# A change to a kernel

A Trainium2 kernel in raw Bass. Each change is traced through the code before it is run; then its result is given, and at the end why.

## The inputs

From the reference program:

~~~python
D_MODEL = 1024
BATCH = 1
SEQ = 256
DEPTH = 1
DEC_BATCH = 8
DEC_SEQ = 4
PAST_LEN = 2048
PAGE_SIZE = 128
HEAD_DIM = 64
D_MIX = D_MODEL
N_HEADS_A = 6
N_HEADS_B = 6
N_GROUPS_C = 4
D_A = N_HEADS_A * HEAD_DIM
D_B = N_HEADS_B * HEAD_DIM
D_C = D_MIX - D_A - D_B
C_GROUP = D_C // N_GROUPS_C
POOL_WINDOWS = (2, 4, 8, 16)
POOL_BUF = max(POOL_WINDOWS) - 1
CONV_A = 3
CONV_B = 31
D_IN = 3 * D_A + 2 * D_B + D_C
IN_SPLITS = (D_A, 2 * D_A, 3 * D_A, 3 * D_A + D_B, 3 * D_A + 2 * D_B)
N_EXPERTS = 64
TOP_K = 8
N_EXPERT_GROUPS = 8
TOPK_GROUPS = 4
D_EXPERT = 256
D_SHARED = 256
ROUTED_SCALE = 2.5
N_MOD = 6
EPS = 1e-6
kernel_name = 'hybrid_conv_pool_moe_adaln_decode_step'
_drawn_inputs = setup_inputs
def setup_inputs(seed: int = 0) -> dict:
    key = jax.random.key(seed)
    ks = iter(jax.random.split(key, 40))
    def nrm(shape, s):
        return jax.random.normal(next(ks), shape, jnp.float32) * s
    L = DEPTH
    return {
        'x_prompt': nrm((BATCH, SEQ, D_MODEL), 1.0),
        'x_sample': nrm((DEC_BATCH, DEC_SEQ, D_MODEL), 1.0),
        'c_prompt': nrm((BATCH, D_MODEL), 1.0),
        'c_sample': nrm((DEC_BATCH, D_MODEL), 1.0),
        'state_conv_a': nrm((L, DEC_BATCH, CONV_A - 1, D_A), 1.0),
        'state_conv_b': nrm((L, DEC_BATCH, CONV_B - 1, D_B), 1.0),
        'state_pool': nrm((L, DEC_BATCH, POOL_BUF, D_C), 1.0),
        'w_ada': nrm((L, D_MODEL, N_MOD * D_MODEL), 0.5 * D_MODEL ** -0.5),
        'b_ada': nrm((L, N_MOD * D_MODEL), 0.02),
        'norm_mix_g': 1.0 + nrm((L, D_MODEL), 0.02),
        'w_in': nrm((L, D_MODEL, D_IN), D_MODEL ** -0.5),
        'conv_a_w': nrm((L, CONV_A, D_A), CONV_A ** -0.5),
        'conv_b_w': nrm((L, CONV_B, D_B), CONV_B ** -0.5),
        'conv_b_bias': nrm((L, D_B), 0.02),
        'ln_b_g': 1.0 + nrm((L, D_B), 0.02),
        'ln_b_b': nrm((L, D_B), 0.02),
        'pool_w': nrm((L, N_GROUPS_C, C_GROUP, C_GROUP), C_GROUP ** -0.5),
        'pool_scale': 1.0 + nrm((L, D_C), 0.1),
        'w_out': nrm((L, D_MIX, D_MODEL), D_MIX ** -0.5),
        'norm_ffn_g': 1.0 + nrm((L, D_MODEL), 0.02),
        'w_router': nrm((L, D_MODEL, N_EXPERTS), D_MODEL ** -0.5),
        'router_bias': nrm((L, N_EXPERTS), 0.01),
        'w_gate': nrm((L, N_EXPERTS, D_MODEL, D_EXPERT), D_MODEL ** -0.5),
        'w_up': nrm((L, N_EXPERTS, D_MODEL, D_EXPERT), D_MODEL ** -0.5),
        'w_down': nrm((L, N_EXPERTS, D_EXPERT, D_MODEL), D_EXPERT ** -0.5),
        'ws_gate': nrm((L, D_MODEL, D_SHARED), D_MODEL ** -0.5),
        'ws_up': nrm((L, D_MODEL, D_SHARED), D_MODEL ** -0.5),
        'ws_down': nrm((L, D_SHARED, D_MODEL), D_SHARED ** -0.5),
        'final_norm_g': 1.0 + nrm((D_MODEL,), 0.02),
    }
def setup_inputs(seed=0):
    import zlib
    import numpy as np
    out = dict(_drawn_inputs(seed))
    spreads = {}
    factors = {'conv_b_bias': 3.368,
     'ln_b_g': 31.863,
     'ln_b_b': 27.723,
     'final_norm_g': 20.378,
     'pool_scale': 5.577,
     'norm_ffn_g': 3.841,
     'router_bias': 2.67}
    for name, (base, spread) in spreads.items():
        noise = np.random.default_rng([zlib.crc32(name.encode()), seed]).standard_normal(out[name].shape)
        drawn = base * np.exp(spread * noise) if base else spread * noise
        out[name] = __import__('jax').numpy.asarray(drawn.astype(out[name].dtype))
    for name, factor in factors.items():
        out[name] = (out[name] * factor).astype(out[name].dtype)
    return out
~~~

## The kernel

This version passes the check below. Parts that the changes do not touch are left out, as marked.

~~~python
from contextlib import ExitStack
import concourse.bass as bass
from concourse import mybir
F32 = mybir.dt.float32
F32R = mybir.dt.float32r
ALU = mybir.AluOpType
ACT = mybir.ActivationFunctionType
AX_X = mybir.AxisListType.X
P = 128
D = 1024
C = D // P
SEQ, NSEQ, STEPS = 256, 8, 4
NS = NSEQ * STEPS
T = SEQ + NS
TT = 96
NT = T // TT
# ... lines 17 to 23 left out
E, F = 64, 256
GROUPS, TOPG = 8, 4
FC = F // P
# ... lines 27 to 29 left out
CAP = 64
MAXQ = E + T * 8 // CAP
NQ = MAXQ + 4
N_SEQ_ALL = NSEQ + 1
class Jobs:
    def __init__(self):
        self.names, self.bank, self.reader = [], {}, {}
    def add(self, name, bank, reader):
        self.names.append(name)
        self.bank[name], self.reader[name] = bank, reader
    def full(self, name):
# ... lines 41 to 44 left out
    def before(self, name):
# ... lines 46 to 98 left out
def layer(nc, x_prompt, x_sample, c_prompt, c_sample, state_a, state_b, state_p, w_ada, b_ada, norm_mix_g,
          w_in, conv_a_w, conv_b_w, conv_b_bias, ln_b_g, ln_b_b, pool_w, pool_scale, w_out, norm_ffn_g,
          w_router, router_bias, w_gate, w_up, w_down, ws_gate, ws_up, ws_down, final_norm_g,
          y_prompt, y_sample, na_p, nb_p, np_p, na_s, nb_s, np_s):
    J = plan_jobs()
    with ExitStack() as ctx:
        ctx.enter_context(nc.allow_non_contiguous_dma(reason="small vectors and state rows"))
        base = (nc.sbuf_base + 63) // 64 * 64
        def at(kb, name, shape, dt=F32):
            size = 4
            for k in shape[1:]:
                size *= k
            assert base + int(kb * 1024) + size <= nc.sbuf_top, name
            return nc.alloc_sbuf_tensor_at(name, shape, dt, offset=base + int(kb * 1024))
        def sem(name):
            return ctx.enter_context(nc.semaphore(name))
        gu_hi = at(0, "gu_hi", [P, 2, C, 2 * F], F32R)
        gu_lo = at(32, "gu_lo", [P, 2, C, 2 * F], F32R)
# ... lines 117 to 123 stand in the diff
        xT = at(161, "xT", [P, C, T])
        h_hi = at(170, "h_hi", [P, C, T], F32R)
        h_lo = at(179, "h_lo", [P, C, T], F32R)
        hid = at(188, "hid", [P, FC, T])
        hid_hi = at(190.25, "hid_hi", [P, FC, T], F32R)
# ... lines 129 to 141 stand in the diff
        w_out_sb = at(113, "w_out_sb", [P, C, D])
        cat = at(152, "cat", [P, C, T])
# ... lines 144 to 162 left out
        ident = at(196.5, "ident", [P, P])
        ones = at(197, "ones", [P, P])
        rstd = at(197.5, "rstd", [P, T])
        smallv = at(198.75, "smallv", [P, 3, C])
# ... lines 167 to 177 stand in the diff
        pw = at(204.5, "pw", [P, CC, P])
        invc = at(205.5, "invc", [P, CC, KP])
        cT = at(205.625, "cT", [P, C, N_SEQ_ALL])
        iota_i = at(206, "iota_i", [P, KP], mybir.dt.int32)
# ... lines 182 to 187 left out
        c_tok = at(88, "c_tok", [N_SEQ_ALL, D])
        c_sil = at(92, "c_sil", [N_SEQ_ALL, D])
        new_rows = at(170, "new_rows", [NS, 6, DA])
        w_rt = at(188, "w_rt", [P, C, E])
        bias_rt = at(190.25, "bias_rt", [TT, E])
        score = at(199, "score", [TT, NT, E])
        sel = at(199.75, "sel", [TT, NT, E])
        biased = at(203.375, "biased", [TT, NT, E])
        rt_a = at(204.125, "rt_a", [TT, NT, E])
        pair = at(204.875, "pair", [TT, NT * GROUPS, GROUPS])
# ... lines 198 to 202 left out
        before = at(207.375, "before", [TT, TT])
        cum = at(203.375, "cum", [P, E])
        tq_a = at(203.625, "tq_a", [P, E])
        tq_b = at(203.875, "tq_b", [P, E])
# ... lines 207 to 213 stand in the diff
        gu_ps = ctx.enter_context(nc.psum_tensor("gu_ps", [P, 4, 512], F32))
        bank4 = ctx.enter_context(nc.psum_tensor("bank4", [P, 512], F32))
        y_ps = ctx.enter_context(nc.psum_tensor("y_ps", [P, 2 * 512], F32))
        bank7 = ctx.enter_context(nc.psum_tensor("bank7", [P, 512], F32))
        bank = [gu_ps[:, i, :] for i in range(4)] + [bank4[:, :], y_ps[:, 0:512], y_ps[:, 512:], bank7[:, :]]
        def tile(name):
            return bank[J.bank[name]]
# ... lines 221 to 231 left out
        pads, pw_z = sem("pads"), sem("pw_z")
# ... lines 233 to 243 left out
        ln_mean, ln_sq_ready = sem("ln_mean"), sem("ln_sq_ready")
        cat_a, cat_b = sem("cat_a"), sem("cat_b")
# ... lines 246 to 259 stand in the diff
        mid_full = sem("mid_full")
        scat_done, gvec_done = sem("scat_done"), sem("gvec_done")
# ... lines 262 to 264 left out
        y_hi_done, y_lo_done = sem("y_hi_done"), sem("y_lo_done")
        down_full = sem("down_full")
# ... lines 267 to 272 stand in the diff
        def load_flag(eng, row, q):
            return eng.value_load(tab[0:1, row, bass.ds(q, 1)], min_val=0, max_val=E - 1)
        block = ctx.enter_context(nc.Block())
        @block.sync
        def _(sp):
            sp.dma_start(c_tok[0:1, :], c_prompt).then_inc(c_in, 16)
            sp.dma_start(c_tok[1:N_SEQ_ALL, :], c_sample).then_inc(c_in, 16)
            xs = x_sample.rearrange("b t d -> (b t) d")
            sp.dma_start(x_tok[:, 0, :], x_prompt[0, 0:TT, :]).then_inc(x_in, 16)
            sp.dma_start(x_tok[:, 1, :], x_prompt[0, TT:2 * TT, :]).then_inc(x_in, 16)
            sp.dma_start(x_tok[0:SEQ - 2 * TT, 2, :], x_prompt[0, 2 * TT:SEQ, :]).then_inc(x_in, 16)
            sp.dma_start(x_tok[SEQ - 2 * TT:TT, 2, :], xs).then_inc(x_in, 16)
            def load_ada(order, group):
                slot = order % 2
                sp.dma_start(ada[slot][:, :, :],
                             w_ada[0, :, group * D:(group + 1) * D].rearrange("(c p) n -> p c n", p=P)
                             ).then_inc(ada_in[slot], 16)
            load_ada(1, 1)
            sp.wait_ge(psum_full, J.full("hist_p"))
            load_ada(0, 0)
            w_in_v = w_in[0].rearrange("(c p) n -> p c n", p=P)
            for i, (a, b) in enumerate(((3 * DA, 3 * DA + 2 * DB), (0, 3 * DA), (3 * DA + 2 * DB, 3 * DA + 2 * DB + DC))):
                sp.dma_start(w_in_sb[:, :, a:b], w_in_v[:, :, a:b]).then_inc(win_in[i], 16)
            sp.wait_ge(psum_full, J.full("mod1"))
            load_ada(1, 2)
            sp.wait_ge(psum_full, J.full("mod0"))
            load_ada(0, 3)
            sp.wait_ge(psum_full, J.full("mod2"))
            load_ada(1, 4)
            sp.wait_ge(psum_full, J.full("mod3"))
            load_ada(0, 5)
            sp.wait_ge(psum_full, J.full("mod4"))
# ... lines 305 to 332 stand in the diff
            sp.dma_start(yp[TT:2 * TT, :], y_tok[:, 1, :]).then_inc(y_out, 16)
            sp.dma_start(yp[2 * TT:SEQ, :], y_tok[0:SEQ - 2 * TT, 2, :]).then_inc(y_out, 16)
            sp.dma_start(ys, y_tok[SEQ - 2 * TT:TT, 2, :]).then_inc(y_out, 16)
            sp.wait_ge(y_out, 64)
            sp.wait_ge(state_out, 16 * (5 + 3 * NSEQ))
        @block.gpsimd
        def _(pool):
            nc.gpsimd.memset(ident[:, :], 0.0).then_inc(ident_z, 1)
            nc.gpsimd.memset(ones[:, :], 1.0).then_inc(consts, 1)
            pool.wait_ge(ident_z, 1)
            nc.gpsimd.affine_select(out=ident[:, :], in_=ident[:, :], compare_op=ALU.not_equal, fill=1.0, base=0,
                                    pattern=[[-1, P]], channel_multiplier=1).then_inc(consts, 1)
            nc.gpsimd.memset(fold[:, :], 0.0).then_inc(ident_z, 1)
            nc.gpsimd.memset(before[:, :], 1.0).then_inc(ident_z, 1)
            pool.wait_ge(ident_z, 3)
            for i in range(2):
                nc.gpsimd.affine_select(out=fold[:, :], in_=fold[:, :], compare_op=ALU.not_equal, fill=1.0,
                                        base=-i * CAP, pattern=[[-1, CAP]], channel_multiplier=1).then_inc(ident_z, 1)
# ... lines 351 to 357 stand in the diff
            nc.gpsimd.memset(pc[:, :, 0:SP], 0.0).then_inc(pads, 1)
            nc.gpsimd.memset(pw[:, :, :], 0.0).then_inc(pw_z, 1)
            nc.gpsimd.iota(iota_i[:, :], pattern=[[1, KP]], base=1, channel_multiplier=0).then_inc(pads, 1)
            nc.gpsimd.memset(lower[:, :, :], 1.0).then_inc(lowmask, 1)
            pool.wait_ge(lowmask, 1)
            nc.gpsimd.affine_select(out=lower[:, :, :], in_=lower[:, :, :], compare_op=ALU.is_ge, fill=0.0, base=-1,
                                    pattern=[[1, GROUPS], [-1, GROUPS]], channel_multiplier=0).then_inc(lowmask, 1)
            for i, v in enumerate((norm_mix_g[0], norm_ffn_g[0], final_norm_g)):
# ... lines 366 to 380 left out
            pool.wait_ge(pads, 6)
# ... lines 382 to 403 left out
            for buf, first, chunks, start, hist in ((ua, 0, CA, WA, SA), (ub, CA, CB, WB, SB), (pc, CA + CB, CC, WP, SP)):
                nc.gpsimd.tensor_copy(steps[:, first:first + chunks, :].rearrange("p m (b l) -> p m b l", b=NSEQ),
# ... lines 406 to 416 left out
            pool.wait_ge(psum_full, J.full("ln_var"))
            pool.dma_start(w_rt[:, :, :], w_router[0].rearrange("(c p) n -> p c n", p=P)).then_inc(router_in, 16)
            pool.dma_start(bias_rt[:, :], router_bias.broadcast_to([TT, E])).then_inc(router_in, 16)
            def gu_low2(n, slot):
# ... lines 421 to 444 stand in the diff
        def modulate_prompt(act, h, i, shift):
            act.wait_ge(xn_ready[i], 1)
# ... lines 447 to 450 left out
        def _(act):
            act.dma_start(rows[0:KB, :], conv_b_w[0]).then_inc(rows_in, 16)
            act.dma_start(rows[KB:KB + KA, :], conv_a_w[0]).then_inc(rows_in, 16)
            for i, v in enumerate((conv_b_bias, ln_b_g, ln_b_b)):
# ... lines 455 to 464 left out
            def ready(name):
                act.wait_ge(psum_full, J.full(name))
                return tile(name)
            for c in range(C):
                nc.scalar.activation(xT[:, c, :], ready(f"x{c}")[:, 0:T], ACT.Copy).then_inc(act_read, 1)
# ... lines 470 to 476 left out
            for m in range(CA):
                nc.scalar.activation(cat[:, CA + m, :], ready(f"xa{m}")[:, 0:T], ACT.Copy).then_inc(act_read, 1)
                ps = ready(f"ca{m}")
                nc.scalar.activation(ua[:, m, SA:WA], ps[:, 0:SEQ], ACT.Copy)
                nc.scalar.activation(ua[:, m, WA:].rearrange("p (b l) -> p b l", b=NSEQ)[:, :, SA:],
                                     ps[:, SEQ:T].rearrange("p (b l) -> p b l", b=NSEQ), ACT.Copy).then_inc(act_read, 1)
                nc.scalar.activation(ba[:, m, :], ready(f"ba{m}")[:, 0:T], ACT.Copy).then_inc(act_read, 1)
            for m in range(CC):
                ps = ready(f"pc{m}")
                nc.scalar.activation(pc[:, m, SP:WP], ps[:, 0:SEQ], ACT.Copy)
                nc.scalar.activation(pc[:, m, WP:].rearrange("p (b l) -> p b l", b=NSEQ)[:, :, SP:],
                                     ps[:, SEQ:T].rearrange("p (b l) -> p b l", b=NSEQ), ACT.Copy).then_inc(act_read, 1)
            for i, (name, rows_n, cols) in enumerate((("new_a_prompt", SA, DA), ("new_a_sample", NS, DA),
                                                      ("new_b_prompt", SB, DB), ("new_b_sample", NS, DB),
                                                      ("new_p_prompt", SP, DC), ("new_p_sample", NS, DC))):
                nc.scalar.activation(new_rows[0:rows_n, i, 0:cols], ready(name)[0:rows_n, 0:cols],
                                     ACT.Copy).then_inc(act_read, 1)
            act.wait_ge(dve_read, J.read("ln_var"))
            nc.scalar.activation(rstd[:, :], rstd[:, :], ACT.Sqrt).then_inc(ln_rt, 1)
            act.wait_ge(lnn, 1)
            act.wait_ge(ua_done, 2 * CA)
# ... lines 498 to 504 stand in the diff
            act.wait_ge(h_sample[1], 1)
            act.wait_ge(h_prompt[1], C)
            act.wait_ge(state_out, 16 * (5 + 3 * NSEQ))
            nc.scalar.activation(h_hi[:, :, :], hT[:, :, :], ACT.Copy).then_inc(h_hi_ready, 1)
            ps = ready("router")
            nc.scalar.activation(score[:, :, :], ps[0:TT, 0:NT * E].rearrange("p (a e) -> p a e", a=NT),
                                 ACT.Sigmoid).then_inc(act_read, 1)
# ... lines 512 to 532 stand in the diff
                    act.wait_ge(y_full, q)
                    act.wait_ge(gvec_done, q)
                    nc.scalar.activation(y_hi[:, :], y_ps[:, :], ACT.Copy, scale=gvec[:, 1 - s:2 - s])\
                        .then_inc(y_hi_done, 1)
                act.wait_ge(mid_full, q + 1)
                nc.scalar.activation(silg[:, :, :], bank[1][:, 0:FC * CAP].rearrange("p (f j) -> p f j", f=FC),
                                     ACT.Silu).then_inc(silg_done, 1)
# ... lines 540 to 572 stand in the diff
                act.wait_ge(yt_full, k + 1)
                nc.scalar.activation(y_tok[:, k // 2, (k % 2) * 512:(k % 2) * 512 + 512], bank[1 + k][0:TT, :],
                                     ACT.Copy).then_inc(y_copied, 1)
        def add_down(q):
            nc.vector.wait_ge(acc_added, q * C + C)
            for c in range(C):
# ... lines 579 to 585 stand in the diff
            def chain(ins):
                steps[0] += 1
                ins.then_inc(vstep, 1)
                dve.wait_ge(vstep, steps[0])
            def ready(name):
                dve.wait_ge(psum_full, J.full(name))
# ... lines 592 to 594 left out
            dve.wait_ge(pads, 6)
            chain(nc.vector.tensor_copy(place[:, :], place_i[:, :]))
# ... lines 597 to 632 left out
            def rms(h, i, name, shift):
# ... lines 634 to 641 left out
                nc.vector.tensor_tensor(sample(h), sample(h), mod[:, shift, :, 1:].unsqueeze(3)
                                        .broadcast_to([P, C, NSEQ, STEPS]), ALU.add).then_inc(h_sample[i], 1)
# ... lines 644 to 703 left out
            dve.wait_ge(psum_full, J.full("new_b_sample"))
# ... lines 705 to 710 left out
            nc.vector.tensor_tensor(gu_lo[:, 0, 0:CV, :], raw_gu(0)[:, 0:CV, :], gu_hi[:, 0, 0:CV, :].bitcast(F32),
                                    ALU.subtract).then_inc(gu_lo_done, 1)
# ... lines 713 to 727 left out
            for k in range(2 * NT):
                dve.wait_ge(tok_hi_ready, k + 1)
                cols = slice((k % 2) * 512, (k % 2) * 512 + 512)
                nc.vector.tensor_tensor(tok_lo[:, k // 2, cols], ready(f"ht{k}")[0:TT, :],
                                        tok_hi[:, k // 2, cols].bitcast(F32), ALU.subtract).then_inc(dve_read, 1)
# ... lines 733 to 760 left out
            chain(nc.vector.tensor_reduce(gs[:, 0, :], pair[:, :, :], AX_X, ALU.add))
# ... lines 762 to 774 left out
            chain(nc.vector.scalar_tensor_tensor(gates[:, :, :], biased[:, :, :], SCALE,
                                                 gsum[:, 1, :].unsqueeze(2).broadcast_to([TT, NT, E]), ALU.mult,
                                                 ALU.mult))
# ... lines 778 to 784 stand in the diff
                .then_inc(sh_lo, 1)
            ps = ready("rank")
            nc.vector.scalar_tensor_tensor(rankm[:, :, :], ps[0:TT, 0:NT * E].rearrange("p (a e) -> p a e", a=NT), 1.0,
                                           sel[:, :, :], ALU.add, ALU.mult)
            nc.vector.tensor_copy(tq_a[:, :], ps[:, NT * E:NT * E + E]).then_inc(dve_read, 1)
            dve.wait_ge(dve_read, J.read("rank"))
            chain(nc.vector.tensor_scalar(rankm[:, :, :], rankm[:, :, :], -1.0, None, ALU.add))
            chain(nc.vector.tensor_scalar(tq_b[:, :], tq_a[:, :], float(CAP), 1.0, ALU.is_gt, ALU.add))
            for k in range(2, (T - 1) // CAP + 1):
                chain(nc.vector.scalar_tensor_tensor(tq_b[:, :], tq_a[:, :], float(k * CAP), tq_b[:, :], ALU.is_gt,
# ... lines 795 to 811 left out
            chain(nc.vector.tensor_scalar(col[:, 5:6], col[:, 0:1], float(E - 2), None, ALU.is_lt))
            chain(nc.vector.tensor_tensor(col[:, 2:3], col[:, 2:3], col[:, 5:6], ALU.mult))
            chain(nc.vector.tensor_scalar(col[:, 0:1], col[:, 0:1], float(E - 1), None, ALU.min))
            for r, c in enumerate((3, 0, 2, 4)):
                ins = nc.vector.tensor_scalar(diag[:, r, :], ident[:, :], col[:, c:c + 1], None, ALU.mult)
# ... lines 817 to 819 left out
            chain(nc.vector.tensor_copy(base_q[:, :], ps[:, 0:P]))
            nc.vector.tensor_copy(tab[:, :, :], ps[0:1, P:4 * P].rearrange("p (r q) -> p r q", r=3)).then_inc(dve_read, 1)
            dve.wait_ge(dve_read, J.read("tables"))
            nc.vector.tensor_copy(n_chunks[:, :], cum[0:1, E - 1:E]).then_inc(tab_ready, 1)
            dve.wait_ge(tab_ready, 1)
            dve.wait_ge(gu_hi_done, 2)
            nc.vector.tensor_tensor(gu_lo[:, 1, 0:CV, :], raw_gu(1)[:, 0:CV, :], gu_hi[:, 1, 0:CV, :].bitcast(F32),
                                    ALU.subtract).then_inc(gu_lo_done, 1)
# ... lines 828 to 848 stand in the diff
                                                   ALU.mult, ALU.subtract).then_inc(y_lo_done, 1)
                dve.wait_ge(silg_done, q + 1)
                if before:
                    dve.wait_ge(hg_lo_done, q)
                nc.vector.tensor_tensor(hidg[:, :, :], silg[:, :, :],
# ... lines 854 to 872 stand in the diff
                    nc.vector.tensor_tensor(
                        gu_lo[:, bass.ds(slot, 1), 0:CV, :].rearrange("p a c n -> p (a c n)"),
                        gu_raw[:, bass.ds(slot, 1), 0:CV, :, :].rearrange("p a c g f -> p (a c g f)"),
# ... lines 876 to 888 stand in the diff
            chain(nc.vector.tensor_tensor(tmps[:, :, :, :], sample(acc), mod[:, 5, :, 1:].unsqueeze(3)
                                          .broadcast_to([P, C, NSEQ, STEPS]), ALU.mult))
# ... lines 891 to 893 left out
            mean_square(bank[0], D, x2_mean)
# ... lines 895 to 900 left out
        def _(pe):
            def start(name):
                last = J.before(name)
                if last is not None:
                    pe.wait_ge(act_read if J.reader[last] == "act" else dve_read, J.read(last))
# ... lines 906 to 933 left out
            def modulation(order, g):
                slot, nth = order % 2, {1: 1, 0: 1, 2: 2, 3: 2, 4: 3, 5: 3}[g]
                pe.wait_ge(ada_in[slot], 16 * nth)
# ... lines 937 to 1029 left out
            for a in range(NT):
                for b in range(a + 1):
                    nc.tensor.matmul(ps[0:TT, a * E:(a + 1) * E], before[:, :] if b == a else ones[0:TT, 0:TT],
                                     sel[:, b, :], start=(b == 0), stop=(b == a))
            for a in range(NT):
                ins = nc.tensor.matmul(ps[:, NT * E:NT * E + E], ones[0:TT, :], sel[:, a, :], start=(a == 0),
                                       stop=(a == NT - 1))
            done(ins)
            def ring(c, round_):
                if c >= 3:
                    pe.wait_ge(acc_added, round_ * C + C + c - 2)
                return bank[5 + c % 3][:, 0:T]
            pe.wait_ge(sh_lo, 1)
            pe.wait_ge(d_lo_done, 1)
            pe.wait_ge(d_lo2_done, 1)
            for c in range(C):
                cols = slice(c * P, (c + 1) * P)
                exact(ring(c, 0), [((d_hi[:, f, cols], d_lo[:, f, cols]), (hid_hi[:, f, :], hid_lo[:, f, :]))
                                   for f in range(FC)]).then_inc(down_full, 1)
# ... lines 1049 to 1072 stand in the diff
                if before_it:
                    e_before = load_flag(pe, 0, q - 1)
                    pe.wait_ge(hg_lo_done, q)
                    pe.wait_ge(d_lo_done, e_before + 2)
                    pe.wait_ge(d_lo2_done, e_before + 2)
                    pe.wait_ge(acc_added, q * C + C)
                    for half in range(2):
                        cols = slice(half * 512, half * 512 + 512)
                        for f in range(FC):
                            for w in (d_lo, d_hi):
                                ins = nc.tensor.matmul(y_ps[:, cols], hg_hl[:, f, :], w[:, f, cols],
                                                       start=(f == 0 and w is d_lo), stop=(f == FC - 1 and w is d_hi))
                    ins.then_inc(y_full, 1)
                if before_it:
                    pe.wait_ge(scat_done, q)
# ... lines 1088 to 1105 stand in the diff
                    for c in range(C):
                        cols = slice(c * P, (c + 1) * P)
                        ps = ring(c, q)
                        nc.tensor.matmul(ps, y_lo[:, cols], scat[:, 1 - s, :], start=True, stop=False)
                        nc.tensor.matmul(ps, y_hi[:, cols], scat[:, 1 - s, :], start=False, stop=True)\
                            .then_inc(down_full, 1)
# ... lines 1112 to 1123 stand in the diff
            ins.then_inc(x2_square, 1)
            pe.wait_ge(yn_ready, C)
            for a in range(NT):
                for half in range(2):
                    for q in range(4):
                        c = 4 * half + q
                        ins = nc.tensor.transpose(bank[1 + 2 * a + half][0:TT, q * P:(q + 1) * P],
                                                  yT[:, c, a * TT:(a + 1) * TT], ident[:, :])
                    ins.then_inc(yt_full, 1)
_INS = ["x_prompt", "x_sample", "c_prompt", "c_sample", "state_conv_a", "state_conv_b", "state_pool", "w_ada", "b_ada",
        "norm_mix_g", "w_in", "conv_a_w", "conv_b_w", "conv_b_bias", "ln_b_g", "ln_b_b", "pool_w", "pool_scale",
        "w_out", "norm_ffn_g", "w_router", "router_bias", "w_gate", "w_up", "w_down", "ws_gate", "ws_up", "ws_down",
        "final_norm_g"]
_OUTS = [(1, SEQ, D), (NSEQ, STEPS, D), (1, 1, SA, DA), (1, 1, SB, DB), (1, 1, SP, DC),
# ... lines 1138 to 1153 left out
~~~

## The check

Each version is built for the chip and then run in the instruction-level simulator with its race detector on. The run must end, and the outputs must be finite and agree with the reference within bounds. A version can fail by a data race, a semaphore race, a deadlock, NaN or inf, wrong values, a read of memory that it has not written, or a refusal by the build. The simulator fills memory that was never written with NaN and refuses most reads of bytes that still belong to an earlier tile. The race detector takes semaphore waits and drains, with what follows from them, as order. Queue order serves between TensorE's matmuls and transposes, except in the row-tile case below; on another engine it does not order a compute instruction's write after an earlier compute instruction's read, whatever the distance. It also counts as data races, when nothing orders them, two engines on one PSUM bank and 32-partition quadrant, reads included; two matmuls from different row tiles of one tiling mode into one bank and quadrant; and two Pool instructions in which different Q7 cores both read or both write the same 16 partitions, the cores being counted from each operand's start partition. A wait on an engine's compute instruction covers its earlier compute instructions. Most reads of SBUF or PSUM bytes last written under another tensor's name are refused, padding included.

## Change 1, to the kernel above

~~~diff
--- before.py
+++ after.py
@@ -117,7 +117,7 @@
         d_hi = at(64, "d_hi", [P, FC, D], F32R)
         d_lo = at(72, "d_lo", [P, FC, D], F32R)
         gu_raw = at(80, "gu_raw", [P, 2, C, 2, F])
-        d_raw = at(112, "d_raw", [P, 2, FC, D])
+        d_raw = at(112, "d_raw", [P, FC, D])
         tok_hi = at(128, "tok_hi", [TT, NT, D], F32R)
         tok_lo = at(140, "tok_lo", [TT, NT, D], F32R)
         acc = at(152, "acc", [P, C, T])
@@ -129,13 +129,15 @@
         hid_lo = at(192.5, "hid_lo", [P, FC, T], F32R)
         y_hi = at(170, "y_hi", [P, D], F32R)
         y_lo = at(174, "y_lo", [P, D], F32R)
-        xg_hl = at(178, "xg_hl", [P, C, 2 * CAP], F32R)
-        gu_tok = at(182, "gu_tok", [P, 2 * F])
-        hg_hl = at(184, "hg_hl", [P, FC, 2 * CAP], F32R)
-        scat = at(185, "scat", [P, 2, T], F32R)
-        silg = at(187.25, "silg", [P, FC, CAP])
-        hidg = at(188, "hidg", [P, FC, CAP])
-        gvec = at(188.5, "gvec", [P, 2])
+        xg_hl = [at(120, "xg_hl0", [P, 2, C, 2 * CAP], F32R),
+                 at(178, "xg_hl1", [P, 2, C, 2 * CAP], F32R)]
+        gu_tok = at(186, "gu_tok", [P, 2 * F])
+        hg_hl = at(188, "hg_hl", [P, FC, 2 * CAP], F32R)
+        scat = at(189, "scat", [P, 2, T], F32R)
+        silg = at(191.25, "silg", [P, FC, CAP])
+        hidg = at(191.75, "hidg", [P, FC, CAP])
+        gvec = at(192.25, "gvec", [P, 2])
+        gate_col = at(192.3125, "gate_col", [TT, 2, 2, NT])
         w_in_sb = at(0, "w_in_sb", [P, C, 3 * DA + 2 * DB + DC])
         x_tok = at(68.25, "x_tok", [TT, NT, D])
         ada = [at(81, "ada0", [P, C, D]), at(113, "ada1", [P, C, D])]
@@ -167,11 +169,11 @@
         gates = at(199, "gates", [TT, NT, E])
         rankm = at(199.75, "rankm", [TT, NT, E])
         fold = at(200.5, "fold", [P, CAP])
-        place = at(200.75, "place", [TT, 2 * CAP])
+        place = at(200.75, "place", [TT, CAP])
         base_q = at(201.25, "base_q", [P, P])
         tab = at(201.75, "tab", [1, 3, P], mybir.dt.int32)
         n_chunks = at(203.25, "n_chunks", [1, 1], mybir.dt.int32)
-        pick = at(203.375, "pick", [TT, 2, NT, 2 * CAP], F32R)
+        pick = at(203.375, "pick", [TT, 2, NT, 2, CAP], F32R)
         gmul = at(203.375, "gmul", [P, C, N_SEQ_ALL])
         vecs = at(203.75, "vecs", [P, 3, 38])
         badaT = at(204.25, "badaT", [P, 6, C])
@@ -207,7 +209,7 @@
         col = at(204.125, "col", [P, 8])
         diag = at(204.25, "diag", [P, 4, P])
         q_iota_i = at(202.75, "q_iota_i", [P, 2], mybir.dt.int32)
-        place_i = at(206.875, "place_i", [TT, 2 * CAP], mybir.dt.int32)
+        place_i = at(206.875, "place_i", [TT, CAP], mybir.dt.int32)
         y_tok = at(0, "y_tok", [TT, NT, D])
         yT = at(16, "yT", [P, C, T])
         sqT = at(32, "sqT", [P, C, T])
@@ -246,14 +248,15 @@
         diff_ready = sem("diff_ready")
         h_hi_ready, h_lo_ready, tok_hi_ready = sem("h_hi_ready"), sem("h_lo_ready"), sem("tok_hi_ready")
         lowmask = sem("lowmask")
-        raw_in = {(k, s): sem(f"{k}_in{s}") for k in ("gu", "d") for s in range(2)}
+        gu_in = [sem("gu_in0"), sem("gu_in1")]
+        d_in = sem("d_in")
         gu_hi_done, d_hi_done = sem("gu_hi_done"), sem("d_hi_done")
         gu_lo_done, d_lo_done = sem("gu_lo_done"), sem("d_lo_done")
         gu_lo2_done, d_lo2_done = sem("gu_lo2_done"), sem("d_lo2_done")
         sh_gu_done, sh_silu, sh_hid, sh_hi, sh_lo = sem("sh_gu_done"), sem("sh_silu"), sem("sh_hid"), sem("sh_hi"), sem("sh_lo")
         sel_ready, diag_ready, tab_ready = sem("sel_ready"), sem("diag_ready"), sem("tab_ready")
-        pick_done = sem("pick_done")
-        xg_full = sem("xg_full")
+        pick_done, gate_col_done = sem("pick_done"), sem("gate_col_done")
+        xg_hi_full, xg_lo_full = sem("xg_hi_full"), sem("xg_lo_full")
         xg_hi_done, xg_lo_done = sem("xg_hi_done"), sem("xg_lo_done")
         gu_full = sem("gu_full")
         gu_tok_done = sem("gu_tok_done")
@@ -267,6 +270,7 @@
         acc_added = sem("acc_added")
         x2_square, x2_mean = sem("x2_square"), sem("x2_mean")
         yn_ready, yt_full, y_copied = sem("yn_ready"), sem("yt_full"), sem("y_copied")
+        gathered = gu_ps[:, 2:4, :].rearrange("p b (c h j) -> p (b c) h j", c=C // 2, h=2)
         def raw_gu(slot):
             return gu_raw[:, slot, :, :, :].rearrange("p c g f -> p c (g f)")
         CV = C - 2
@@ -305,28 +309,32 @@
             sp.dma_start(w_out_sb[:, :, :], w_out[0].rearrange("(c p) n -> p c n", p=P)).then_inc(wout_in, 16)
             sp.wait_ge(psum_full, J.full("mod5"))
             def load_gu(slot, gate, up):
-                sp.dma_start(gu_raw[:, slot, :, 0, :], gate).then_inc(raw_in["gu", slot], 16)
-                sp.dma_start(gu_raw[:, slot, :, 1, :], up).then_inc(raw_in["gu", slot], 16)
-            def load_d(slot, w):
-                sp.dma_start(d_raw[:, slot, :, :], w).then_inc(raw_in["d", slot], 16)
+                sp.dma_start(gu_raw[:, slot, :, 0, :], gate).then_inc(gu_in[slot], 16)
+                sp.dma_start(gu_raw[:, slot, :, 1, :], up).then_inc(gu_in[slot], 16)
+            def load_d(w):
+                sp.dma_start(d_raw[:, :, :], w).then_inc(d_in, 16)
             def expert(w, e):
                 return w[0, bass.ds(e, 1)].rearrange("e (c p) n -> p (e c) n", p=P)
             load_gu(0, ws_gate[0].rearrange("(c p) n -> p c n", p=P), ws_up[0].rearrange("(c p) n -> p c n", p=P))
             load_gu(1, expert(w_gate, 0), expert(w_up, 0))
             sp.wait_ge(psum_full, J.full(f"out{C - 1}"))
-            load_d(0, ws_down[0].rearrange("(c p) n -> p c n", p=P))
-            load_d(1, expert(w_down, 0))
-            def load_item(n, slot):
+            load_d(ws_down[0].rearrange("(c p) n -> p c n", p=P))
+            def load_gu_item(n, slot):
                 sp.wait_ge(gu_lo_done, n - 1)
                 sp.wait_ge(gu_lo2_done, n - 1)
                 load_gu(slot, expert(w_gate, n - 1), expert(w_up, n - 1))
-                sp.wait_ge(d_lo_done, n - 1)
-                sp.wait_ge(d_lo2_done, n - 1)
-                load_d(slot, expert(w_down, n - 1))
+            def load_d_item(n):
+                sp.wait_ge(d_lo_done, n)
+                sp.wait_ge(d_lo2_done, n)
+                load_d(expert(w_down, n - 1))
+            load_gu_item(2, 0)
+            load_d_item(1)
             with sp.Fori(0, (E - 2) // 2) as i:
-                load_item(i * 2 + 2, 0)
-                load_item(i * 2 + 3, 1)
-            load_item(E, 0)
+                load_gu_item(i * 2 + 3, 1)
+                load_d_item(i * 2 + 2)
+                load_gu_item(i * 2 + 4, 0)
+                load_d_item(i * 2 + 3)
+            load_d_item(E)
             sp.wait_ge(y_copied, 2 * NT)
             yp, ys = y_prompt[0], y_sample.rearrange("b t d -> (b t) d")
             sp.dma_start(yp[0:TT, :], y_tok[:, 0, :]).then_inc(y_out, 16)
@@ -351,7 +359,7 @@
                 pool.wait_ge(ident_z, 4 + i)
             nc.gpsimd.affine_select(out=before[:, :], in_=before[:, :], compare_op=ALU.is_ge, fill=0.0, base=-1,
                                     pattern=[[1, TT]], channel_multiplier=-1).then_inc(ident_z, 1)
-            nc.gpsimd.iota(place_i[:, :], pattern=[[0, 2], [1, CAP]], base=0, channel_multiplier=0).then_inc(pads, 1)
+            nc.gpsimd.iota(place_i[:, :], pattern=[[1, CAP]], base=0, channel_multiplier=0).then_inc(pads, 1)
             nc.gpsimd.iota(q_iota_i[:, :], pattern=[[1, 2]], base=0, channel_multiplier=1).then_inc(pads, 1)
             nc.gpsimd.memset(ua[:, :, 0:SA], 0.0).then_inc(pads, 1)
             nc.gpsimd.memset(ub[:, :, 0:SB], 0.0).then_inc(pads, 1)
@@ -421,24 +429,24 @@
                 pool.wait_ge(gu_hi_done, n + 1)
                 nc.gpsimd.tensor_tensor(gu_lo[:, slot, CV:, :], raw_gu(slot)[:, CV:, :],
                                         gu_hi[:, slot, CV:, :].bitcast(F32), ALU.subtract).then_inc(gu_lo2_done, 1)
-            def d_low2(n, slot):
+            def d_low2(n):
                 pool.wait_ge(d_hi_done, n + 1)
-                nc.gpsimd.tensor_tensor(d_lo[:, 1, :], d_raw[:, slot, 1, :], d_hi[:, 1, :].bitcast(F32),
+                nc.gpsimd.tensor_tensor(d_lo[:, 1, :], d_raw[:, 1, :], d_hi[:, 1, :].bitcast(F32),
                                         ALU.subtract).then_inc(d_lo2_done, 1)
             gu_low2(0, 0)
-            d_low2(0, 0)
+            d_low2(0)
             pool.wait_ge(sh_gu_done, 1)
             for c in range(C):
                 nc.gpsimd.memset(acc[:, c, :], 0.0).then_inc(acc_added, 1)
             gu_low2(1, 1)
             gu_low2(2, 0)
             with pool.Fori(0, (E - 2) // 2) as i:
-                d_low2(i * 2 + 1, 1)
+                d_low2(i * 2 + 1)
                 gu_low2(i * 2 + 3, 1)
-                d_low2(i * 2 + 2, 0)
+                d_low2(i * 2 + 2)
                 gu_low2(i * 2 + 4, 0)
-            d_low2(E - 1, 1)
-            d_low2(E, 0)
+            d_low2(E - 1)
+            d_low2(E)
         def rsqrt_root(act, i):
             act.wait_ge(dve_read, J.read(f"rms{i + 1}"))
             nc.scalar.activation(rstd[:, :], rstd[:, :], ACT.Sqrt).then_inc(root[i], 1)
@@ -498,7 +506,7 @@
             for m in range(CB):
                 nc.scalar.activation(cat[:, CA + m, :], vb[:, m, :], ACT.Silu, bias=vecs[:, m, 36:37],
                                      scale=vecs[:, m, 35:36]).then_inc(cat_b, 1)
-            act.wait_ge(raw_in["gu", 0], 32)
+            act.wait_ge(gu_in[0], 32)
             nc.scalar.activation(gu_hi[:, 0, :, :], raw_gu(0), ACT.Copy).then_inc(gu_hi_done, 1)
             rsqrt_root(act, 1)
             modulate_prompt(act, hT, 1, 3)
@@ -512,21 +520,22 @@
             for k in range(2 * NT):
                 nc.scalar.activation(tok_hi[:, k // 2, (k % 2) * 512:(k % 2) * 512 + 512], ready(f"ht{k}")[0:TT, :],
                                      ACT.Copy).then_inc(tok_hi_ready, 1)
-            act.wait_ge(raw_in["d", 0], 16)
-            nc.scalar.activation(d_hi[:, :, :], d_raw[:, 0, :, :], ACT.Copy).then_inc(d_hi_done, 1)
-            act.wait_ge(raw_in["gu", 1], 32)
+            act.wait_ge(d_in, 16)
+            nc.scalar.activation(d_hi[:, :, :], d_raw[:, :, :], ACT.Copy).then_inc(d_hi_done, 1)
+            act.wait_ge(gu_in[1], 32)
             nc.scalar.activation(gu_hi[:, 1, :, :], raw_gu(1), ACT.Copy).then_inc(gu_hi_done, 1)
             act.wait_ge(sh_gu_done, 1)
             nc.scalar.activation(hid[:, :, :], gu_ps[:, 0:FC, 0:T], ACT.Silu).then_inc(sh_silu, 1)
             act.wait_ge(sh_hid, 1)
             nc.scalar.activation(hid_hi[:, :, :], hid[:, :, :], ACT.Copy).then_inc(sh_hi, 1)
-            act.wait_ge(raw_in["gu", 0], 64)
+            act.wait_ge(gu_in[0], 64)
             nc.scalar.activation(gu_hi[:, 0, :, :], raw_gu(0), ACT.Copy).then_inc(gu_hi_done, 1)
-            def gather_high(q):
-                act.wait_ge(xg_full, q + 1)
-                nc.scalar.activation(xg_hl[:, :, 0:CAP], bank[2].rearrange("p (c j) -> p c j", c=C), ACT.Copy)\
+            def gather_high(pair, s):
+                act.wait_ge(xg_hi_full, pair + 1)
+                nc.scalar.activation(xg_hl[s][:, :, :, 0:CAP].rearrange("p h c j -> p c h j"), gathered, ACT.Copy)\
                     .then_inc(xg_hi_done, 1)
-            def act_chunk(q, s, before):
+            def act_chunk(q, r, pair, before):
+                s = r % 2
                 act.wait_ge(gu_full, q + 1)
                 nc.scalar.activation(gu_tok[:, :], bank[0], ACT.Copy).then_inc(gu_tok_done, 1)
                 if before:
@@ -540,33 +549,30 @@
                 nc.scalar.activation(scat[:, s, :], bank[4][:, 0:T], ACT.Copy).then_inc(scat_done, 1)
                 act.wait_ge(hidg_done, q + 1)
                 nc.scalar.activation(hg_hl[:, :, 0:CAP], hidg[:, :, :], ACT.Copy).then_inc(hg_hi_done, 1)
-                gather_high(q + 1)
+                if r % 2 == 0:
+                    gather_high(pair + 1, 1 - r // 2)
                 e = load_flag(act, 0, q)
                 split_d = load_flag(act, 2, q)
                 with act.If(split_d == 1):
-                    slot = (e + 1) % 2
-                    act.wait_ge(raw_in["d", 0], ((e + 1) // 2) * 16 + 16)
-                    act.wait_ge(raw_in["d", 1], ((e + 2) // 2) * 16)
-                    act.wait_ge(gu_full, 1)
-                    nc.scalar.activation(d_hi[:, :, :], d_raw[:, bass.ds(slot, 1), :, :].rearrange("p a f n -> p (a f) n"),
-                                         ACT.Copy).then_inc(d_hi_done, 1)
+                    act.wait_ge(d_in, e * 16 + 32)
+                    nc.scalar.activation(d_hi[:, :, :], d_raw[:, :, :], ACT.Copy).then_inc(d_hi_done, 1)
                 split_gu = load_flag(act, 1, q)
                 with act.If(split_gu == 1):
                     slot = (e + 1) % 2
-                    act.wait_ge(raw_in["gu", 0], ((e + 3) // 2) * 32 + 32)
-                    act.wait_ge(raw_in["gu", 1], ((e + 4) // 2) * 32)
+                    act.wait_ge(gu_in[0], ((e + 3) // 2) * 32 + 32)
+                    act.wait_ge(gu_in[1], ((e + 4) // 2) * 32)
                     act.wait_ge(gu_full, 1)
                     nc.scalar.activation(gu_hi[:, bass.ds(slot, 1), :, :].rearrange("p a c n -> p (a c n)"),
                                          gu_raw[:, bass.ds(slot, 1), :, :, :].rearrange("p a c g f -> p (a c g f)"),
                                          ACT.Copy).then_inc(gu_hi_done, 1)
             act.wait_ge(tab_ready, 1)
             last = act.value_load(n_chunks[0:1, 0:1], min_val=E, max_val=MAXQ)
-            gather_high(0)
-            act_chunk(0, 0, False)
-            with act.Fori(0, MAXQ // 2) as i:
-                with act.If(last > i * 2):
-                    act_chunk(i * 2 + 1, 1, True)
-                    act_chunk(i * 2 + 2, 0, True)
+            gather_high(0, 0)
+            act_chunk(0, 0, 0, False)
+            with act.Fori(0, MAXQ // 4) as i:
+                with act.If(last > i * 4):
+                    for r in range(1, 5):
+                        act_chunk(i * 4 + r, r % 4, i * 2 + r // 2, True)
             act.wait_ge(x2_mean, 1)
             nc.scalar.activation(rstd[:, :], rstd[:, :], ACT.Sqrt).then_inc(root[2], 1)
             for k in range(2 * NT):
@@ -579,7 +585,6 @@
                 nc.vector.wait_ge(down_full, q * C + c + 1)
                 nc.vector.tensor_tensor(acc[:, c, :], bank[5 + c % 3][:, 0:T], acc[:, c, :], ALU.add)\
                     .then_inc(acc_added, 1)
-            nc.vector.wait_ge(acc_added, q * C + 2 * C)
         @block.vector
         def _(dve):
             steps = [0]
@@ -778,7 +783,7 @@
             dve.wait_ge(sh_silu, 1)
             nc.vector.tensor_tensor(hid[:, :, :], hid[:, :, :], gu_ps[:, FC:2 * FC, 0:T], ALU.mult).then_inc(sh_hid, 1)
             dve.wait_ge(d_hi_done, 1)
-            nc.vector.tensor_tensor(d_lo[:, 0, :], d_raw[:, 0, 0, :], d_hi[:, 0, :].bitcast(F32), ALU.subtract)\
+            nc.vector.tensor_tensor(d_lo[:, 0, :], d_raw[:, 0, :], d_hi[:, 0, :].bitcast(F32), ALU.subtract)\
                 .then_inc(d_lo_done, 1)
             dve.wait_ge(sh_hi, 1)
             nc.vector.tensor_tensor(hid_lo[:, :, :], hid[:, :, :], hid_hi[:, :, :].bitcast(F32), ALU.subtract)\
@@ -828,21 +833,27 @@
             dve.wait_ge(gu_hi_done, 3)
             nc.vector.tensor_tensor(gu_lo[:, 0, 0:CV, :], raw_gu(0)[:, 0:CV, :], gu_hi[:, 0, 0:CV, :].bitcast(F32),
                                     ALU.subtract).then_inc(gu_lo_done, 1)
-            def places(q, s, e):
+            def places(q, e, s, half):
                 nc.vector.scalar_tensor_tensor(
-                    pick[:, s, :, :], place[:, :].unsqueeze(1).broadcast_to([TT, NT, 2 * CAP]),
-                    base_q[0:TT, bass.ds(q, 1)], rankm[:, :, bass.ds(e, 1)].broadcast_to([TT, NT, 2 * CAP]),
+                    pick[:, s, :, half, :], place[:, :].unsqueeze(1).broadcast_to([TT, NT, CAP]),
+                    base_q[0:TT, bass.ds(q, 1)], rankm[:, :, bass.ds(e, 1)].broadcast_to([TT, NT, CAP]),
                     ALU.add, ALU.is_equal).then_inc(pick_done, 1)
-            def gather_low(q):
-                dve.wait_ge(xg_full, q + 1)
-                nc.vector.tensor_copy(xg_hl[:, :, CAP:], bank[3].rearrange("p (c j) -> p c j", c=C))\
+                nc.vector.tensor_copy(gate_col[:, s, half, :],
+                                      gates[:, :, bass.ds(e, 1)].rearrange("p a e -> p (a e)")).then_inc(gate_col_done, 1)
+            def gather_low(pair, s):
+                dve.wait_ge(xg_lo_full, pair + 1)
+                nc.vector.tensor_copy(xg_hl[s][:, :, :, CAP:].rearrange("p h c j -> p c h j"), gathered)\
                     .then_inc(xg_lo_done, 1)
-            def dve_chunk(q, s, before):
+            def dve_chunk(q, r, pair, before):
+                s = r % 2
                 e = load_flag(dve, 0, q)
-                e_next = load_flag(dve, 0, q + 1)
-                if before:
-                    dve.wait_ge(mid_full, q)
-                places(q + 1, 1 - s, e_next)
+                split_gu, split_d = load_flag(dve, 1, q), load_flag(dve, 2, q)
+                if r % 2 == 0:
+                    next_experts = [load_flag(dve, 0, q + 2), load_flag(dve, 0, q + 3)]
+                    if before:
+                        dve.wait_ge(mid_full, q)
+                    for half, e_next in enumerate(next_experts):
+                        places(q + 2 + half, e_next, 1 - r // 2, half)
                 if before:
                     dve.wait_ge(y_hi_done, q)
                     nc.vector.scalar_tensor_tensor(y_lo[:, :], y_ps[:, :], gvec[:, 1 - s:2 - s], y_hi[:, :].bitcast(F32),
@@ -854,19 +865,17 @@
                                         bank[1][:, FC * CAP:2 * FC * CAP].rearrange("p (f j) -> p f j", f=FC),
                                         ALU.mult).then_inc(hidg_done, 1)
                 nc.vector.tensor_copy(gvec[:, s:s + 1], bank[1][:, FC * 2 * CAP:FC * 2 * CAP + 1]).then_inc(gvec_done, 1)
-                gather_low(q + 1)
                 dve.wait_ge(hg_hi_done, q + 1)
                 nc.vector.tensor_tensor(hg_hl[:, :, CAP:], hidg[:, :, :], hg_hl[:, :, 0:CAP].bitcast(F32), ALU.subtract)\
                     .then_inc(hg_lo_done, 1)
+                if r % 2:
+                    gather_low(pair + 1, 1 - r // 2)
                 if before:
                     add_down(q)
-                split_d = load_flag(dve, 2, q)
                 with dve.If(split_d == 1):
                     dve.wait_ge(d_hi_done, e + 2)
-                    nc.vector.tensor_tensor(d_lo[:, 0, :], d_raw[:, bass.ds((e + 1) % 2, 1), 0, :]
-                                            .rearrange("p a n -> p (a n)"), d_hi[:, 0, :].bitcast(F32),
+                    nc.vector.tensor_tensor(d_lo[:, 0, :], d_raw[:, 0, :], d_hi[:, 0, :].bitcast(F32),
                                             ALU.subtract).then_inc(d_lo_done, 1)
-                split_gu = load_flag(dve, 1, q)
                 with dve.If(split_gu == 1):
                     slot = (e + 1) % 2
                     dve.wait_ge(gu_hi_done, e + 4)
@@ -876,13 +885,15 @@
                         gu_hi[:, bass.ds(slot, 1), 0:CV, :].bitcast(F32).rearrange("p a c n -> p (a c n)"),
                         ALU.subtract).then_inc(gu_lo_done, 1)
             last = dve.value_load(n_chunks[0:1, 0:1], min_val=E, max_val=MAXQ)
-            places(0, 0, 0)
-            gather_low(0)
-            dve_chunk(0, 0, False)
-            with dve.Fori(0, MAXQ // 2) as i:
-                with dve.If(last > i * 2):
-                    dve_chunk(i * 2 + 1, 1, True)
-                    dve_chunk(i * 2 + 2, 0, True)
+            places(0, 0, 0, 0)
+            places(1, load_flag(dve, 0, 1), 0, 1)
+            gather_low(0, 0)
+            dve_chunk(0, 0, 0, False)
+            with dve.Fori(0, MAXQ // 4) as i:
+                with dve.If(last > i * 4):
+                    for r in range(1, 5):
+                        dve_chunk(i * 4 + r, r % 4, i * 2 + r // 2, True)
+            dve.wait_ge(acc_added, (last + 3) // 4 * (4 * C) + 2 * C)
             for c in range(C):
                 nc.vector.scalar_tensor_tensor(xT[:, c, 0:SEQ], acc[:, c, 0:SEQ], mod[:, 5, c, 0:1], xT[:, c, 0:SEQ],
                                                ALU.mult, ALU.add)
@@ -1049,24 +1060,33 @@
             pe.wait_ge(diag_ready, 1)
             done(nc.tensor.matmul(start("tables"), ones[:, :], diag[:, :, :].rearrange("p r q -> p (r q)"),
                                   start=True, stop=True))
-            def gather(q, s):
-                pe.wait_ge(pick_done, q + 1)
-                for b, tok in ((2, tok_hi), (3, tok_lo)):
-                    for c in range(C):
-                        for a in range(NT):
-                            ins = nc.tensor.matmul(bank[b][:, c * CAP:(c + 1) * CAP], tok[:, a, c * P:(c + 1) * P],
-                                                   pick[:, s, a, 0:CAP], start=(a == 0), stop=(a == NT - 1))
-                ins.then_inc(xg_full, 1)
-            def pe_chunk(q, s, before_it):
+            def gather(tok, s, full):
+                for c in range(C):
+                    for a in range(NT):
+                        ins = nc.tensor.matmul(gathered[:, c, :, :].rearrange("p h j -> p (h j)"),
+                                               tok[:, a, c * P:(c + 1) * P],
+                                               pick[:, s, a, :, :].rearrange("p h j -> p (h j)"),
+                                               start=(a == 0), stop=(a == NT - 1))
+                ins.then_inc(full, 1)
+            def gather_high(pair, s, first):
+                pe.wait_ge(pick_done, pair * 2 + 2)
+                if not first:
+                    pe.wait_ge(xg_lo_done, pair)
+                gather(tok_hi, s, xg_hi_full)
+            def gather_low(pair, s):
+                pe.wait_ge(xg_hi_done, pair + 1)
+                gather(tok_lo, s, xg_lo_full)
+            def pe_chunk(q, r, pair, before_it):
+                s, half, t = r % 2, r % 2, r // 2
                 e = load_flag(pe, 0, q)
-                pe.wait_ge(xg_hi_done, q + 1)
-                pe.wait_ge(xg_lo_done, q + 1)
+                pe.wait_ge(xg_hi_done, pair + 1)
+                pe.wait_ge(xg_lo_done, pair + 1)
                 pe.wait_ge(gu_lo_done, e + 2)
                 pe.wait_ge(gu_lo2_done, e + 2)
                 slot = (e + 1) % 2
                 for k in range(C):
                     for w in (gu_lo, gu_hi):
-                        ins = nc.tensor.matmul(bank[0], xg_hl[:, k, :],
+                        ins = nc.tensor.matmul(bank[0], xg_hl[t][:, half, k, :],
                                                w[:, bass.ds(slot, 1), k, :].rearrange("p a n -> p (a n)"),
                                                start=(k == 0 and w is gu_lo), stop=(k == C - 1 and w is gu_hi))
                 ins.then_inc(gu_full, 1)
@@ -1088,18 +1108,25 @@
                     pe.wait_ge(gvec_done, q)
                     pe.wait_ge(silg_done, q)
                     pe.wait_ge(hidg_done, q)
-                for a in range(NT):
-                    nc.tensor.transpose(bank[4][:, a * TT:(a + 1) * TT], pick[:, s, a, :].bitcast(F32),
-                                        ident[0:TT, 0:TT])
-                for a in range(NT):
-                    nc.tensor.matmul(bank[1][:, 2 * FC * CAP:2 * FC * CAP + 1], pick[:, s, a, :].bitcast(F32),
-                                     gates[:, a, bass.ds(e, 1)], start=(a == 0), stop=(a == NT - 1))
+                for rows_at in (0, CAP):
+                    for a in range(NT):
+                        nc.tensor.matmul(bank[4][rows_at:rows_at + CAP, a * TT:(a + 1) * TT],
+                                         pick[:, t, a, half, :].bitcast(F32), ident[0:TT, 0:TT], start=True, stop=True)
+                pe.wait_ge(gate_col_done, q + 1)
+                for rows_at in (0, CAP):
+                    for a in range(NT):
+                        nc.tensor.matmul(bank[1][rows_at:rows_at + CAP, 2 * FC * CAP:2 * FC * CAP + 1],
+                                         pick[:, t, a, half, :].bitcast(F32), gate_col[:, t, half, a:a + 1],
+                                         start=(a == 0), stop=(a == NT - 1))
                 pe.wait_ge(gu_tok_done, q + 1)
                 for j in range(2 * FC):
                     ins = nc.tensor.matmul(bank[1][:, j * CAP:(j + 1) * CAP], gu_tok[:, j * P:(j + 1) * P], fold[:, :],
                                            start=True, stop=True)
                 ins.then_inc(mid_full, 1)
-                gather(q + 1, 1 - s)
+                if half == 0:
+                    gather_high(pair + 1, 1 - t, False)
+                else:
+                    gather_low(pair + 1, 1 - t)
                 if before_it:
                     pe.wait_ge(y_hi_done, q)
                     pe.wait_ge(y_lo_done, q)
@@ -1112,12 +1139,13 @@
             pe.wait_ge(dve_read, J.read("tables"))
             pe.wait_ge(tab_ready, 1)
             last = pe.value_load(n_chunks[0:1, 0:1], min_val=E, max_val=MAXQ)
-            gather(0, 0)
-            pe_chunk(0, 0, False)
-            with pe.Fori(0, MAXQ // 2) as i:
-                with pe.If(last > i * 2):
-                    pe_chunk(i * 2 + 1, 1, True)
-                    pe_chunk(i * 2 + 2, 0, True)
+            gather_high(0, 0, True)
+            gather_low(0, 0)
+            pe_chunk(0, 0, 0, False)
+            with pe.Fori(0, MAXQ // 4) as i:
+                with pe.If(last > i * 4):
+                    for r in range(1, 5):
+                        pe_chunk(i * 4 + r, r % 4, i * 2 + r // 2, True)
             pe.wait_ge(sq_ready[2], 1)
             for c in range(C):
                 ins = nc.tensor.matmul(bank[0][:, 0:T], ones[:, :], sqT[:, c, :], start=(c == 0), stop=(c == C - 1))
~~~

### Trace

1. Hunks in order.
 - `d_raw` becomes one 8 KiB buffer.
 - `xg_hl` becomes two paired buffers; `gu_tok`, `hg_hl`, `scat`, `silg`, `hidg` and `gvec` move; `gate_col` is new.
 - `place` and `place_i` shrink to CAP; `pick` gains a half index.
 - Semaphores: `gu_in`, `d_in`, `gate_col_done`, `xg_hi_full`, `xg_lo_full`. `gathered` views banks 2 and 3.
 - SP: new load order. Pool: iota shape and `d_low2`. ACT: split waits and paired `gather_high`.
 - `add_down` loses its last wait.
 - DVE: `places` per half, `gather_low` on odd chunks, flags loaded earlier, a final `acc_added` wait.
 - PE: gather in high and low halves, matmuls replacing transposes, column halves in banks 4 and 1, loops of four.

2. Addresses in KiB. `d_raw` 112–120; `xg_hl0` is 2·8·128·4 = 8 KiB, 120–128, ending at `tok_hi`. `xg_hl1` 178–186 starts where `y_lo` ends. `gu_tok` 186–188, `hg_hl` 188–189, `scat` 189–191.25, `silg` to 191.75, `hidg` to 192.25, `gvec` 8 bytes, `gate_col` 192.3125 plus 48 bytes, below 192.5. No live pair overlaps inside the loop.

3. Do the moved tensors hit shared-expert data? `hid` is 188–190.25 and `hid_hi` 190.25–192.5. ACT writes `silg`, `scat` and `hg_hl` after `mid_full`; PE issues that after its `sh_lo` wait and the shared down matmuls, so the last readers are covered.

4. `gate_col` is different: DVE writes it in `places(0, 0, 0, 0)`, before any `mid_full`, inside `hid_hi`. PE's reader is the shared `exact(ring(c, 0), ...)`. The `tables` matmul comes after it on PE, and DVE copies that result into `base_q` and `tab` before `places`. The line binding `ps` there is left out, but a legal copy needs the tables result, and a wait on a PE instruction covers its earlier ones. DVE's own read for `hid_lo` is closed through `sh_lo` and PE.

5. Does the single `d_raw` count correctly? The loads are shared (16), expert 0 (32), expert e ((e+2)·16). ACT waits `d_in, e * 16 + 32`: 32 for e=0, 528 for e=31, 1040 for e=63. The next load waits for both `d_lo_done` and `d_lo2_done` at n, so ACT, DVE and Pool have all finished reading item n−1. This also keeps ACT from rewriting `d_hi` under Pool. PE's use of `d_hi` ends before `mid_full` q+1, which ACT itself waits for before it writes `silg`.

6. Could the SP order deadlock? It is gu 2, d 1, gu 3, d 2, gu 4, d 3, … gu 64, d 63, d 64. d 1 waits for d item 0, split up front. gu 3 waits for gu items 0 and 1, also up front. d 2 waits for item 1, split in chunk 0. Expert e needs d e+1, whose predecessor gu e+2 only waits for gu item e, and then gu e+3, whose predecessor d e+1 waits for d item e. Nothing waits on its own successor. 31 trips end at gu 64 and d 63; the tail adds d 64.

7. Pair indexing. r=1,2,3,4 give pair 2i, 2i+1, 2i+1, 2i+2, which is q//2; t = r//2 for r%4 is pair%2; half is q%2. MAXQ=64+36=100, 25 trips reach q=100, and the last flag read is 103, inside 128 columns.

8. First chunks by hand. DVE brings `pick_done` to 2; PE gathers high 0, ACT copies, PE gathers low 0, DVE copies: `xg_hi_done`=1, `xg_lo_done`=1. Chunk 0: DVE places 2 and 3 in pick[1] (`pick_done`=4); PE after `mid_full`=1 does gather_high(1), needing 4 and `xg_lo_done` 1. ACT copies it at the end of chunk 0. Chunk 1: PE after `mid_full`=2 needs `xg_hi_done` 2, gathers low; DVE copies it before `add_down(1)`, and PE reaches its down matmuls afterwards without needing that copy. Chunk 2 needs both at 2. No cycle appears. Banks 2 and 3 alternate PE, ACT, PE, DVE, each with a wait.

9. Reuse of pick and gate_col. At q=2 DVE waits `mid_full` 2, so chunk 1, the last reader of slot 0, is over; places 4 and 5 then write slot 0. At q=100 the same wait reads 100. `gate_col_done, q + 1` is 1 at q=0 and 3 at q=2, met by `places(2)`. `xg_hl[1-t]` is rewritten only after `xg_hi_full`, behind chunk q−1's gu matmuls on PE.

10. Does removing the wait in `add_down` expose `acc`? The next call starts with `q * C + C`, which is the removed value. DVE's write of `gvec` after its older read in `y_lo` is covered by `hg_lo_done, q`. At the end `(last + 3) // 4 * (4 * C) + 2 * C`: last=100 gives 816 = 16 + 100·8. last=97 also gives 25 trips and 816. Equal to the increments.

11. New matmuls. `pick[:, t, a, half, :]` is [96,64], out [64,96] at partitions 0 and 64, ident [96,96]: shapes agree and the result is the old transpose, both row copies filled. The PSUM page of the Trainium skill says `first_mm` clears by quadrant, so the two halves of the gate column in bank 1 do not disturb each other, and each group finishes before the folds. Output starts 0 and 64 are legal column tiles by the TensorE page; the row tile is the same in both.

12. `gathered`: 512 = 4·2·64, c 0–3 in bank 2, 4–7 in bank 3, 128 columns per matmul. The copies have three free dimensions. Each c group is complete before the next `start` clears the bank. `xg_hl` is filled in both halves before reading.

13. Surplus chunks. With last=97, chunks up to 100 run and items 97–99 are scattered. Their `base_q` comes from left-out lines, which must leave those picks empty; the printed code already clamps `col` to E−1, and the old loop scattered one surplus item when last was odd. This stays the open doubt, together with the larger number of `load_flag` registers on DVE.

14. Weighing: no certain fault was met. The riskiest new access is DVE's early `gate_col` write inside `hid_hi`, closed by the `tables` result consumed in `tensor_copy(base_q[:, :], ps[:, 0:P])`. If a fault exists, surplus chunks giving wrong values are likeliest. The forecast is a pass.

Verdict before the run: it passes the check (chance of passing: 77 in 100).

### Result

The version deadlocked.

~~~text
DeadlockException: Deadlock detected!
simulate(): machine quiescent with 43 timeline(s) still parked — deadlock:
  core 0 I-2162: parked on SemWait { wait: SyncWait { sync_type: semaphore, id: 188, ant_name: Some("down_full"), wait_mode: sem_ge_reg, wait_value: None, wait_reg: Some("DVE_tmp_2159") }, receive_overhead_ns: 7 }
  core 0 I-227: parked on SemWait { wait: SyncWait { sync_type: semaphore, id: 159, ant_name: Some("d_lo_done"), wait_mode: sem_ge_reg, wait_value: None, wait_reg: Some("SP_tmp_216") }, receive_overhead_ns: 0 }
  core 0 I-380: parked on SemWait { wait: SyncWait { sync_type: semaphore, id: 157, ant_name: Some("d_hi_done"), wait_mode: sem_ge_reg, wait_value: None, wait_reg: Some("Pool_tmp_377") }, receive_overhead_ns: 35 }
  core 0 I-4114: parked on SemWait { wait: SyncWait { sync_type: semaphore, id: 174, ant_name: Some("xg_hi_done"), wait_mode: sem_ge_reg, wait_value: None, wait_reg: Some("PE_tmp_4111") }, receive_overhead_ns: 29 }
[cut]
~~~

## Trying a fix

PE is parked on `xg_hi_done`, DVE on `down_full`; SP and Pool wait on `d_lo_done` and `d_hi_done`, and the list is cut there. The added line `s, half, t = r % 2, r % 2, r // 2` gives `pe_chunk` a local `half`, but the older `for half in range(2):` under `if before_it:` reuses that name and leaves it at 1. Chunk 0 skips that loop; chunk 1 has 1 anyway. Chunk 2 therefore takes `gather_low(2, 0)` and waits for `xg_hi_done` 3, with two counted. ACT needs `xg_hi_full` 3, which only the skipped `gather_high` gives; DVE needs `down_full` 17, and PE stands before those matmuls. The same value would make even chunks scatter with half 1's picks. The repair must keep the chunk's parity past the loop; renaming the loop variable cures both uses.

~~~diff
--- before.py
+++ after.py
@@ -1097,6 +1097,6 @@
                     pe.wait_ge(d_lo2_done, e_before + 2)
                     pe.wait_ge(acc_added, q * C + C)
-                    for half in range(2):
-                        cols = slice(half * 512, half * 512 + 512)
+                    for y_half in range(2):
+                        cols = slice(y_half * 512, y_half * 512 + 512)
                         for f in range(FC):
                             for w in (d_lo, d_hi):
~~~

With `half` still 0 in even chunks, chunk 2 issues `gather_high(2, 0)`, ACT reaches `xg_hi_done` 3, and chunk 3 gathers low; the same counts hold up to pair 51. The scatter and gate matmuls take their own half again. The patch adds no instruction, wait or byte. What remains is what the deadlock hid: up to three surplus chunks, whose empty picks rest on left-out lines, and races in later chunks. A pass is the likelier outcome. Chance of passing: 83 in 100.

The patched version passed the check.

The run confirms that with the loop variable renamed the chunks no longer deadlock and the outputs agree with the reference; it was not run on a chip. The patch cures the fault: `half` keeps the chunk's parity through its scatter, gate and gather uses. It adds no wait to the source and gives up nothing of the change. The emitted program does differ: even chunks from 2 on now issue `gather_high` with its two waits in place of `gather_low` with one, so the sentence "The patch adds no instruction, wait or byte" holds for the source only. How many surplus chunks ran is not shown, so those left-out lines stay unproven for other inputs.

## Why change 1 failed

A Python function has one binding per local name, and a `for` target rebinds it and leaves its last value behind. The emitted program took the waits which that value chose, and they cannot be met, so a chip would hang too (not run). The rule comes from Python and the code. Before the change the loop was harmless, because `half` had no other use in `pe_chunk`.

The trace in hindsight. Step 7 went wrong: "half is q%2" was read off the assignment and never followed down `pe_chunk`. Step 8 stopped one chunk early: it said "Chunk 2 needs both at 2. No cycle appears" without running chunk 2's own gather.

Step 11's claim that "the result is the old transpose" is false for even chunks from 2 on: they read `pick[:, t, a, 1, :]` and the gate column of the other item. That would have given wrong values had the run continued (not run). Step 9's slot reuse turns on `t` and stands. Its `gate_col_done` count was reckoned for the intended index: with `half` at 1, chunk 2 reads what `places(3)` writes, while its `gate_col_done` wait names the count that `places(2)` meets; its earlier wait for `xg_lo_done` 2 covers that write all the same, so only the data read is wrong.

Step 13's surplus chunks were no demonstrated fault: the failing run stopped in chunk 2, before any surplus chunk, and the patched version passed with the loops of four untouched. Step 14, which named those chunks as the likeliest fault, weighed the wrong risk. The recounts in steps 5, 6 and 10 stand.

To carry over. When a change adds a Python name to a function that emits instructions, search the whole body, kept lines and new ones, for a loop or assignment that rebinds it before a later use. Where the rebinding is conditional, run by hand the first trip in which it is active for each value that the name should have.
